# A change to a kernel

A Trainium2 kernel in raw Bass. Each change is traced through the code before it is run; then its result is given, and at the end why.

## The inputs

From the reference program:

~~~python
D_MODEL = 1024
BATCH = 1
SEQ = 256
DEPTH = 2
CTX_LEN = 256
GRID_W = 64
HEAD_DIM = 64
A_Q_HEADS = 6
A_KV_HEADS = 2
F_GROUPS = 4
F_GROUP_CH = 64
C_Q_HEADS = 6
C_KV_HEADS = 2
WINDOW = 128
Q_BLOCK = 128
ROPE_THETA = 10000.0
AXIS_ROT = HEAD_DIM // 2
D_FF = -(-8 * D_MODEL // (3 * 256)) * 256
NORM_EPS = 1e-6
NEG_INF = -1e30
Q_A_W = A_Q_HEADS * HEAD_DIM
KV_A_W = A_KV_HEADS * HEAD_DIM
F_W = F_GROUPS * F_GROUP_CH
Q_C_W = C_Q_HEADS * HEAD_DIM
KV_C_W = C_KV_HEADS * HEAD_DIM
IN_WIDTH = Q_A_W + 2 * KV_A_W + F_W + Q_C_W + 2 * KV_C_W
MIX_WIDTH = Q_A_W + F_W + Q_C_W
RMS_EPS = 1e-6
N_BRANCH = 3
A_HEADS = 6
A_WIDTH = A_HEADS * HEAD_DIM
A_BLOCK = 256
A_TOPK = 3
A_QCHUNK = 32
B_HEADS = 6
B_WIDTH = B_HEADS * HEAD_DIM
B_KV_DIM = HEAD_DIM
B_TOPK = 256
B_IDX_HEADS = 4
B_IDX_DIM = HEAD_DIM
B_QCHUNK = 128
C_GROUPS = ((128, 1), (512, 4), (2048, 16))
C_SLOTS = 4
C_HEADS = C_SLOTS * len(C_GROUPS)
C_WIDTH = C_SLOTS * HEAD_DIM
C_BLOCK = 128
def setup_inputs(seed=0):
    out = dict(first_inputs(seed))
    for name, value in second_inputs(seed + 1).items():
        if name != "x":
            out[name + "_2"] = value
    return out
def setup_inputs(seed=0):
    import zlib
    import numpy as np
    out = dict(_drawn_inputs(seed))
    spreads = {}
    factors = {'b_ada': 2.869,
     'g_mix': 3.531,
     'q_norm': 8.0,
     'k_norm': 8.0,
     'sink': 8.0,
     'norm_g_2': 3.952,
     'final_norm_g_2': 2.824}
    for name, (base, spread) in spreads.items():
        noise = np.random.default_rng([zlib.crc32(name.encode()), seed]).standard_normal(out[name].shape)
        drawn = base * np.exp(spread * noise) if base else spread * noise
        out[name] = jnp.asarray(drawn.astype(out[name].dtype))
    for name, factor in factors.items():
        out[name] = (out[name] * factor).astype(out[name].dtype)
    return out
~~~

## The kernel

This version passes the check below. Parts that the changes do not touch are left out, as marked.

~~~python
from contextlib import ExitStack
import numpy as np
import concourse.bass as bass
from concourse import mybir
ALU = mybir.AluOpType
ACT = mybir.ActivationFunctionType
AX = mybir.AxisListType
F32 = mybir.dt.float32
F32R = mybir.dt.float32r
P = 128
D = 1024
KC = D // P
# ... lines 13 to 15 left out
DEPTH = 2
# ... lines 17 to 27 left out
SPLIT = 2
SBUF_BASE = 16384
class Count:
    def __init__(self):
        self.n = {}
    def next(self, sem, k=1):
        self.n[id(sem)] = self.n.get(id(sem), 0) + k
        return self.n[id(sem)]
    def now(self, sem):
        return self.n.get(id(sem), 0)
FIRST_BLOCKS = [
# ... lines 39 to 68 left out
def proj_jobs(blocks, tiles, kv_tiles=()):
# ... lines 70 to 83 left out
def build_program(nc, a, consts, out):
    ctx = ExitStack()
    with ctx:
# ... lines 87 to 124 left out
        qkg = sb("qkg", [P, 2, DEPTH, HD])
# ... lines 126 to 172 left out
        psum = ctx.enter_context(nc.psum_tensor("psum", [P, 8, 512], F32))
# ... lines 174 to 182 left out
        def norm_banks(step, l, stream):
            if step == "norm2":
                return (5, 6, 7, 3) if l else (4, 5, 3, 2)
            if stream == 1:
                return (5, 6, 7, 3) if step == "norm1" else (5, 6, 7, 4)
            if step == "norm1" and l == 1:
                return (4, 5, 6, 7)
            return (5, 6, 7, 2) if step == "norm1b" and l == 0 else (5, 6, 7, 3)
        def row_order(step, l):
            found = []
            for a_, b_ in [X, C] if step == "norm1" or (step == "norm1b" and l == 0) else [X]:
                if (step, l) == ("norm2", 1):
                    found.append([(a_, 0), (b_, 0), (a_, 1), (b_, 1)])
                elif step == "norm1b" or (step, l) == ("final", 1):
                    found.append([(a_, 0), (b_, 0), (a_, 1), (a_, None), (b_, 1), (b_, None)])
                elif (step, l) == ("norm1", 1):
# ... lines 199 to 208 left out
        def from_act(step, l, s):
            return (3,) if (step, l, s) == ("norm1", 1, 0) else (1, 3)
        def rows_place(step, l, s, kk):
            if (step, l) == ("norm1", 0):
                return 4 * (kk // 2) + 2 * s + kk % 2 + 1
            return 4 * s + kk + 1
        def splits_beside(step, l, second=None):
            done = slot_of(ada_slots(l) - 1, *beside_slots(l)) // 2 + 1
            return {done: (1, 1), (done + 2 if second is None else second): (2, 0)}
# ... lines 218 to 224 stand in the diff
        gains_loaded = sem("gains_loaded")
        masks_loaded = sem("masks_loaded")
        unit_loaded = [sem(f"unit_loaded{i}") for i in range(RING)]
# ... lines 228 to 248 left out
        xnT_done = sem("xnT_done")
        hT_ready = sem("hT_ready")
        hTh_ready = sem("hTh_ready")
# ... lines 252 to 255 left out
        resid_ready = sem("resid_ready")
# ... lines 257 to 280 left out
        gated = sem("gated")
# ... lines 282 to 303 left out
        dve_chain = sem("dve_chain")
        pool_chain = sem("pool_chain")
        act_chain = sem("act_chain")
        X, C = (0, 1), (2, 3)
        program = [("ada", 0), ("norm1", 0), ("proj1", 0), ("att1", 0), ("wout1", 0), ("norm1b", 0), ("ffn", 0),
                   ("norm1", 1), ("proj1", 1), ("att1", 1), ("wout1", 1), ("norm1b", 1), ("ffn", 1)]
        for l in range(DEPTH):
            program += [("norm2", l), ("proj2", l), ("gates2", l), ("att2", l), ("merge2", l), ("wout2", l)]
        program += [("final", 1)]
        def tiles_of(l):
            return X + C if l == 0 else X
        def jobs1(l):
            return proj_jobs(FIRST_BLOCKS, tiles_of(l), () if l == 0 else C)
# ... lines 317 to 325 left out
        def pairs_first(l):
            found = []
            streams = [(X, 0, 512)] + ([(C, 256, 512)] if l == 0 else [])
# ... lines 329 to 370 left out
        for step, l in program:
# ... lines 372 to 439 left out
        for step, l in program:
            if step in ("ada", "att1"):
                for n, (la, b) in enumerate(ADA_HEAD if step == "ada" else ADA_BESIDE[l]):
# ... lines 443 to 445 left out
                    if step == "ada" and n in (0, 3):
                        pieces = FIRST_BLOCKS[0]["pieces"]
                        done = (half_used, 1) if n == 0 else (group_done, len(tiles_of(l)))
# ... lines 449 to 457 left out
            if step in ("wout1", "wout2"):
                tiles = tiles_of(l) if step == "wout1" else X
# ... lines 460 to 577 left out
        def _(pe):
# ... lines 579 to 583 left out
            def bank(b):
                if b in freed:
                    pe.wait_ge(*freed.pop(b))
# ... lines 587 to 630 left out
            def turn_sums(l):
# ... lines 632 to 634 left out
                for n in range(2):
                    if l == 0:
                        pe.wait_ge(resid_ready, 8 + 2 * (n + 1))
                    else:
                        pe.wait_ge(evac_dve, c.now(evac_dve) - 1 + n)
                    for kk, b in enumerate(norm_banks("norm2", l, 0)):
# ... lines 641 to 645 left out
                        if n == 1:
                            mm.then_inc(xnT_done, 1)
                            freed[b] = (hT_ready, row0[0] + kk + 1)
            def turn_normed(pairs):
                pe.wait_ge(xn_ready, xn0[0] + 4)
                for kk in pairs:
# ... lines 652 to 656 left out
                    mm.then_inc(xnT_done, 1)
# ... lines 658 to 662 left out
                turn_rows("norm1", 0, 0, tiles=(0,))
# ... lines 664 to 666 left out
                turn_rows("norm1", 0, 0, tiles=(1,))
# ... lines 668 to 678 left out
                    turn_rows("norm1", 0, 1, (0, 1), by_tile=False)
# ... lines 680 to 682 left out
                        (1, 1): lambda: turn_rows("norm1", 0, 1, (2, 3), by_tile=False)}
# ... lines 684 to 693 left out
            def turn_rows(step, l, s, pairs=range(KC // 2), tiles=(0, 1), by_tile=True):
                order = [(n, kk) for n in tiles for kk in pairs]
                if not by_tile:
                    order = [(n, kk) for kk in pairs for n in tiles]
                for n, kk in order:
                    pe.wait_ge(diag_ready, diag0[0] + 2 * s + n + 1)
                    b = norm_banks(step, l, s)[kk]
                    o = bank(b) if n == 0 else ps[b]
                    for x in range(2):
                        k = 2 * kk + x
# ... lines 704 to 706 left out
                    if n == 1:
                        mm.then_inc(xnT_done, 1)
                        freed[b] = (hT_ready, row0[0] + rows_place(step, l, s, kk))
            def norm(streams, step, l):
                row0[0], diag0[0] = c.now(hT_ready), c.now(diag_ready)
                c.next(hT_ready, 4 * streams)
                c.next(diag_ready, 2 * streams)
# ... lines 714 to 726 left out
            def wide(us, groups, w, free, between=None, ring=WIDE, order=None, in_front={}, fresh=None):
                banks, arrived = [], 0
                for hf, n in order or [(hf, n) for hf in range(2) for n in range(len(groups))]:
# ... lines 730 to 740 left out
                    for k in range(4):
                        if (hf, n, k) in in_front:
                            in_front[hf, n, k]()
                        if fresh and n % 2 == 0:
                            rows_at(*fresh, n // 2, 4 * hf + k)
# ... lines 746 to 750 left out
                    if (hf, n) == (0, len(groups) - 1):
                        mm.then_inc(half_used, 1)
                        if between:
                            between()
# ... lines 755 to 764 left out
            def proj(blocks, jobs, ring, fresh):
                order, in_front = None, {}
                if fresh == ("norm1", 0):
                    in_front = start_between()
                if fresh == ("norm1", 1):
                    order = [(0, 0), (0, 1), (1, 0), (0, 2), (0, 3), (1, 1), (1, 2), (1, 3)]
                    in_front = {(0, 2): lambda: turn_rows("norm1", 1, 1, by_tile=False)}
                pj[0] = 0
                ready = []
                nq = 0
                def turn_roped(leave=0):
                    while len(ready) > leave:
                        v, slot, lo, chunks = ready.pop(0)
                        pe.wait_ge(roped_ready, v)
                        for c0 in range(0, chunks, 4):
                            turn(min(4, chunks - c0), lambda n: roped[:, slot, lo + P * (c0 + n):lo + P * (c0 + n) + P])
                def between_halves(b):
                    if blocks is SECOND_BLOCKS:
                        turn_roped(1 if b == 1 else 0)
                    elif b == 2:
                        turn_roped(2)
                    if blocks is SECOND_BLOCKS and b in AGAIN:
                        turn_normed(AGAIN[b])
                    if blocks is SECOND_BLOCKS and b - 1 in INDEX_AT:
# ... lines 789 to 797 stand in the diff
                    first = fresh == ("norm1", 0) and b == 0
                    wide(FIRST_UNITS if first else (unit[0], unit[0] + 1),
                         [(lambda n, at=at + P * t: (hTh[:, n, at:at + P], hTl[:, n, at:at + P]), lo, hi)
# ... lines 801 to 807 stand in the diff
                            n_roped[0] += 1
                            ready.append((n_roped[0], nq % 2, lo, 5 if blk.get("dup") else (hi - lo) // P))
                            nq += 1
                turn_roped()
            n_roped = [0]
            def attention(steps, second, beside, vals_ready):
# ... lines 814 to 842 left out
                def values(u):
# ... lines 844 to 854 left out
                    if u["n"] == 1:
                        freed[at] = (gated, u["gate1"]) if second else (mix_split, u["pair"] + 1)
# ... lines 857 to 899 left out
            def wout(tiles, lhs, merged=False, in_last={}):
# ... lines 901 to 909 left out
            def ffn(l):
                tiles = tiles_of(l)
# ... lines 912 to 947 left out
                                    turn_rows("norm1b", l, 1, by_tile=False)
# ... lines 949 to 1005 left out
            for step, l in program:
# ... lines 1007 to 1011 left out
                        turn_rows(step, l, 0, by_tile=step == "norm1b")
# ... lines 1013 to 1020 left out
                if step == "att1":
# ... lines 1022 to 1024 left out
                    pe.wait_ge(tp_evac, c.now(tp_evac))
                    attention(att[step, l], False, paced(beside_first(l), *beside_slots(l)), c.now(evac_act))
                if step == "gates2":
                    ready2[0] = c.now(evac_act)
# ... lines 1029 to 1032 left out
                if step == "att2":
                    if l == 0:
                        pe.wait_ge(masks_rounded, 2)
                    pe.wait_ge(tp_evac, c.now(tp_evac))
                    attention(att[step, l], True, merge_gates(), ready2[0])
                if step == "wout1":
                    pe.wait_ge(mix_split, pairs_until("att1", l))
                    pe.wait_ge(mixT_ready, c.now(mixT_ready))
                    in_last = {}
                    if l == 0:
                        norm(2, "norm1b", 0)
                        in_last = {(1, 3, 2): lambda: turn_rows("norm1b", 0, 0, by_tile=False)}
                    wout(tiles_of(l), lambda n, t: mixT(n, P * t, P * t + P, False), in_last=in_last)
# ... lines 1046 to 1060 left out
        def _(act):
# ... lines 1062 to 1068 left out
            def norm_rows(s, step, l):
                for t, hf in row_order(step, l)[s]:
                    if hf is not None:
# ... lines 1072 to 1075 left out
                        continue
                    c.next(rstd_ready)
            n_split, n_used, passed = [0], [0], [1]
            def split_ahead(ahead=SPLIT):
                while n_split[0] < min(n_used[0] + ahead, barriers[passed[0]]):
                    w = n_split[0]
                    u, m, _, _ = splits[w]
                    act.wait_ge(*loaded(u))
                    if w >= SPLIT:
                        act.wait_ge(*splits[w - SPLIT][2:])
                    act.activation(wh[:, w % SPLIT, 0:m], raw[:, u % RING, 0:m], ACT.Copy).then_inc(hi_ready, 1)
                    n_split[0] += 1
# ... lines 1088 to 1098 left out
            def proj(blocks, jobs, first, l=0):
                pj[0] = 0
                ring = WIDE if first else PJ
                def root(t):
                    return 1.0 if first else rstd[:, t if l else 2 + t:t + 1 if l else 3 + t]
                ready, fresh = [], []
                nq = 0
                def keep_roped(entry):
                    chunk, t, lo, chunks = entry
                    n = 4 * P if first else SEQ
                    view = qkT[:, 0:(8 if first else 25) * n].rearrange("p (c n) -> p c n", n=n)
                    for c0 in range(0, chunks, 4):
                        m = min(4, chunks - c0)
                        at = chunk + lo // P + c0
                        evac_turn(view[:, at:at + m, P * t:P * t + P], m)
                for b, blk in enumerate(blocks):
                    n_used[0] += 1
                    split_ahead()
# ... lines 1117 to 1125 stand in the diff
                            n_used[0] += 1
                            split_ahead()
                        if blk["kind"] == "qk":
# ... lines 1129 to 1131 left out
                            if blk["norm"]:
                                act.wait_ge(group_done, c.now(group_done) + 1)
# ... lines 1134 to 1136 left out
                            fresh.append((blk["chunk"], t, lo, 5 if blk.get("dup") else (hi - lo) // P))
                            nq += 1
                        else:
# ... lines 1140 to 1148 stand in the diff
                            for hf in range(2):
                                half = slice(512 * hf, 512 * hf + 512)
# ... lines 1151 to 1157 stand in the diff
            n_qk = [0]
            def attention(steps, splits_at, second, four_at=()):
                gate = 0
                def keep_gate():
# ... lines 1162 to 1165 left out
                    n_used[0] += 1
# ... lines 1167 to 1187 left out
                def lead(j):
# ... lines 1189 to 1192 left out
                    if second:
                        act.wait_ge(gated, u["gate1"])
# ... lines 1195 to 1199 left out
                for i in range(len(steps) + behind):
                    if i in splits_at:
                        ahead, lift = splits_at[i]
                        passed[0] += lift
                        split_ahead(ahead)
# ... lines 1205 to 1218 left out
                    if second:
                        split_ahead()
# ... lines 1221 to 1232 left out
            def norm(streams, which, l, step):
                done, row0 = c.now(xnT_done), c.now(hT_ready)
                c.next(xnT_done, 4 * streams)
                c.next(hT_ready, 4 * streams)
                def lead_rows(s, pairs):
                    for kk in pairs:
                        act.wait_ge(xnT_done, done + 4 * s + kk + 1)
                        o = ps[norm_banks(step, l, s)[kk]]
                        for x in range(2):
                            k = 2 * kk + x
                            h, i = hTh[:, k, SEQ * s:SEQ * s + SEQ], o[:, SEQ * x:SEQ * x + SEQ]
                            act.activation(h, i, ACT.Identity, bias=mod[:, l, 3 * which, k, s:s + 1],
                                           scale=scl[:, l, which, k, s:s + 1]).then_inc(hTh_ready, 1)
                        if kk in from_act(step, l, s):
                            if s and kk in from_act(step, l, 0):
                                act.wait_ge(hT_ready, row0 + rows_place(step, l, 0, kk))
# ... lines 1249 to 1266 left out
                for s in range(streams):
                    split_ahead(1 + s)
                    norm_rows(s, step, l)
                    split_ahead(1 + s)
# ... lines 1271 to 1273 left out
                    if step == "norm1" and s == 0:
                        split_ahead(2)
                    lead_rows(s, (2, 3))
                split_ahead()
            turned0 = [0]
            def lead_pairs(pairs, banks, at, scale):
                for kk in pairs:
                    act.wait_ge(xnT_done, turned0[0] + kk + 1)
                    for x in range(2):
                        k = 2 * kk + x
                        act.activation(hTh[:, k, at:at + SEQ], ps[banks[kk]][:, SEQ * x:SEQ * x + SEQ], ACT.Copy,
                                       scale=scale(k)).then_inc(hTh_ready, 1)
            def lead_normed(l, pairs):
                lead_pairs(pairs, AGAIN_BANKS, 0, lambda k: cols[:, 48 + 8 * l + k:49 + 8 * l + k])
            def norm2(l):
# ... lines 1289 to 1295 left out
                turned0[0] = c.now(xnT_done)
                c.next(xnT_done, 8)
                c.next(hT_ready, 8)
                banks = norm_banks("norm2", l, 0)
                split_ahead(1)
                for t, hf in ((0, 0), (1, 0), (0, 1)) if l else ((0, 0), (0, 1)):
                    sums(t, hf)
                if l == 0:
                    split_ahead()
                lead_pairs((0, 1), banks, SEQ, lambda k: gain(l, k))
                split_ahead()
# ... lines 1307 to 1321 left out
            def ffn(l):
                nt = len(tiles_of(l))
                f0, g0, _ = ffn_first[l]
                a0 = c.now(actv_ready)
# ... lines 1326 to 1352 left out
                n_used[0] += 33
            for step, l in program:
                if step == "norm1":
                    norm(2, 0, l, step)
                if step == "norm1b":
                    norm(len(tiles_of(l)) // 2, 1, l, step)
                if step == "norm2":
                    norm2(l)
# ... lines 1361 to 1367 stand in the diff
                    attention(att[step, l], splits_beside(step, l), False,
                              [slot_of(ada_slots(l) + n, *beside_slots(l)) for n in range(2 * n_four(l))])
                if step in ("wout1", "wout2"):
                    tiles = tiles_of(l) if step == "wout1" else X
                    for hf in range(2):
                        for t in tiles:
                            rows_from[t] = [*rows_from[t][:hf], (evac_dve, c.next(evac_dve)), *rows_from[t][hf + 1:]]
                    c.next(group_done, 2 * len(tiles))
                    for n in range(4):
                        n_used[0] += 1
                        if n < 3:
                            split_ahead()
                if step == "gates2":
                    pj[0] = 0
                    for k in range(4):
                        evac_group(gsil[:, 2 * k:2 * k + 2, :].rearrange("p c n -> p (c n)"), (0, 512), ACT.Silu,
                                   ring=WIDE)
                        n_used[0] += 1
                        split_ahead(1 if k == 3 else 2)
                if step == "att2":
                    attention(att[step, l], {}, True)
                if step == "merge2":
                    for p in range(4):
# ... lines 1391 to 1395 left out
                        n_used[0] += 1
                        if p:
                            lead_merged(p - 1)
                        split_ahead()
                    lead_merged(3)
                if step == "ffn":
                    ffn(l)
                    for t in tiles_of(l):
                        rows_from[t] = [(resid_ready, c.next(resid_ready)) for _ in range(2)]
        @block.vector
        def _(dve):
# ... lines 1407 to 1414 left out
            n_split, n_used, passed = [0], [0], [1]
            def split_ahead(ahead=SPLIT):
                while n_split[0] < min(n_used[0] + ahead, barriers[passed[0]]):
                    rest(splits[n_split[0]][0], 0)
                    n_split[0] += 1
# ... lines 1420 to 1445 left out
            def ada_keep(la, b, at=2):
# ... lines 1447 to 1462 left out
                elif b in (3, 9):
                    n, g0 = b // 6, (16, 32)[b // 6]
                    own(dve.scalar_tensor_tensor(
# ... lines 1466 to 1485 stand in the diff
                for la, b in blocks:
                    ada_take(la, b, BESIDE)
                    yield
                    ada_keep(la, b, BESIDE)
                    yield
                    if la == 0 and b // 2 in (2, 5):
                        gate_keep(1, b // 2, b % 2, BESIDE)
# ... lines 1493 to 1498 stand in the diff
                        hi = hTh[:, 2 * kk:2 * kk + 2, at]
                        if kk in from_act(step, l, s):
                            slot = hval[:, 1 + kk // 2, :]
                            c.next(hTh_ready, 2)
# ... lines 1503 to 1509 stand in the diff
                                dve.tensor_scalar(slot[:, SEQ * x:SEQ * x + SEQ], p_[:, SEQ * x:SEQ * x + SEQ],
# ... lines 1511 to 1516 stand in the diff
                    rows(0, (0, 1))
                    ada_take(*ADA_HEAD[2], 1)
                    ada_keep(*ADA_HEAD[2])
                    make_diag(1)
# ... lines 1521 to 1534 stand in the diff
                    rows(s, (0, 1))
                    if step == "norm1" and s == 0:
                        split_ahead(2)
                    if (step, l, s) == ("norm1b", 0, 0):
                        in_norm.pop()()
                    rows(s, (2, 3))
                    split_ahead(2)
            def low_pairs(pairs, banks, at, scale):
                for kk in pairs:
                    dve.wait_ge(hTh_ready, c.next(hTh_ready, 2))
                    for x in range(2):
                        k = 2 * kk + x
                        ins = dve.scalar_tensor_tensor(
                            out=hTl[:, k, at:at + SEQ], in0=ps[banks[kk]][:, SEQ * x:SEQ * x + SEQ], scalar=scale(k),
                            in1=hTh[:, k, at:at + SEQ].bitcast(F32), op0=ALU.mult, op1=ALU.subtract)
                    own(ins, hT_ready)
            def low_normed(l, pairs):
# ... lines 1552 to 1557 stand in the diff
                low_pairs((2, 3), banks, SEQ, lambda k: gain(l, k))
                c.next(rstd_ready, 2)
                if l:
                    return
# ... lines 1562 to 1574 left out
                    hms_ready)
            def proj(blocks, jobs, first, l):
                nq = 0
                n_normed = sum(blocks[b].get("norm", False) for b, _, _, _ in jobs)
# ... lines 1579 to 1587 stand in the diff
                        if t == 1 and not first:
                            n_used[0] += 1
                            split_ahead()
                        if b >= 7:
                            next(picks)
                        continue
# ... lines 1594 to 1596 left out
                    dve.wait_ge(evac_act, c.now(evac_act))
# ... lines 1598 to 1615 left out
                    if roped_in:
                        table = (rope1 if first else rope2)[:, t, 64:128]
# ... lines 1618 to 1625 left out
                    if first:
# ... lines 1627 to 1646 left out
                        else:
                            own(ins, roped_ready)
                    tps[0] += 2 if blk.get("dup") else 1
# ... lines 1650 to 1657 stand in the diff
                                                       ALU.mult))
                            index_part(*INDEX_AT[b])
            tps = [0]
# ... lines 1661 to 1666 left out
            def attention(steps, second, splits_at, beside=None):
# ... lines 1668 to 1693 left out
                def gate(j):
                    u = steps[j]
                    if u["n"] == 1:
                        dve.wait_ge(evac_act, gsil_kept[0])
                        dve.wait_ge(pv_done, u["step"] + 1)
                        own(dve.tensor_tensor(mixv[:, u["pair"] % 2, :], ps[OUT][:, 0:SEQ],
                                              gsil[:, u["chunk"], :], ALU.mult), gated)
                n, gates_split = len(steps), 0
                for i in range(n + 5):
# ... lines 1703 to 1716 left out
                    if i in splits_at:
                        ahead, lift = splits_at[i]
                        passed[0] += lift
                        split_ahead(ahead)
                    if second:
                        while gates_split < GATES_BY[min(max(i - 1, 0), 18)]:
                            gates_split += 1
                            n_used[0] += 1
                            c.next(group_done)
                            c.next(evac_act)
                        split_ahead()
            def beside_first(l):
                yield from ada_beside(ADA_BESIDE[l])
                for n in range(n_four(l)):
# ... lines 1731 to 1736 left out
            gsil_kept = [0]
            def group_bank(ring):
                dve.wait_ge(group_done, c.next(group_done))
# ... lines 1740 to 1750 stand in the diff
            def wout(tiles, gated):
                pj[0] = 0
                for hf in range(2):
# ... lines 1754 to 1762 stand in the diff
                            in_norm.append(lambda: deliver(3, 1, gated))
                            continue
                        deliver(t, hf, gated)
                    n_used[0] += 1
                    if hf == 0:
                        split_ahead()
            def ffn(l):
                tiles = tiles_of(l)
                nt = len(tiles)
                f0, g0, d0 = ffn_first[l]
                s0, p0, a0, y0 = c.now(silu_ready), c.now(prod_done), c.now(actv_ready), c.now(ysum_done)
# ... lines 1774 to 1789 left out
                def add_down(i, j):
                    for n, t in enumerate(tiles):
# ... lines 1792 to 1810 left out
                    two(3, j)
                def gated_down(tiles_):
                    for n in tiles_:
# ... lines 1814 to 1819 stand in the diff
                            dve.tensor_tensor(y, ps[DOWN_LAST[x]][:, :], gates[:, t // 2, 1, half], ALU.mult)\
                                .then_inc(ysum_done, 1)
                            if t in C:
                                c.next(resid_ready)
                                continue
                            dve.wait_ge(ysum_done, y0 + 18 * nt + x + 1)
                            own(dve.tensor_tensor(r, r, y, ALU.add), resid_ready)
# ... lines 1827 to 1833 left out
                def gate_sums(n0, n1):
                    for t in tiles[n0:n1]:
# ... lines 1836 to 1845 left out
                n_used[0] += 33
                gated_down(range(2))
                if nt == 4:
                    split_ahead(1)
# ... lines 1850 to 1855 left out
                if l == DEPTH - 1:
# ... lines 1857 to 1880 left out
            def merge(l):
# ... lines 1882 to 1887 left out
                for p in range(4):
                    for n, br in enumerate(MERGE_BRANCHES):
                        if n == 2:
                            n_used[0] += 1
# ... lines 1892 to 1899 left out
                    split_ahead()
# ... lines 1901 to 1908 left out
            for step, l in program:
                if step == "ada":
                    start_up()
                if step == "norm1":
# ... lines 1913 to 1918 left out
                if step == "norm1b":
                    norm(len(tiles_of(l)) // 2, 1, l, step)
# ... lines 1921 to 1924 left out
                if step == "proj1":
                    proj(FIRST_BLOCKS, jobs1(l), True, l)
                    c.next(group_done, len(jobs1(l)))
                if step == "proj2":
# ... lines 1929 to 1933 left out
                    proj(SECOND_BLOCKS, jobs2, False, l)
                    c.next(group_done, len(jobs2))
                if step == "gates2":
                    for n in range(len(GATE_UNITS)):
# ... lines 1938 to 1940 left out
                        n_used[0] += 1
                        split_ahead(1 if n == 3 else 2)
# ... lines 1943 to 1945 left out
                if step == "att2":
                    gsil_kept[0] = c.now(evac_act)
                    attention(att[step, l], True, {})
                if step == "wout1":
                    wout(tiles_of(l), True)
# ... lines 1951 to 1959 left out
        def _(pool):
# ... lines 1961 to 1966 left out
            def add_gated():
                for n in range(4):
                    t, half = C[n // 2], slice(512 * (n % 2), 512 * (n % 2) + 512)
                    pool.wait_ge(ysum_done, 76 + n + 1)
                    pool.tensor_tensor(resid[:, t, half], resid[:, t, half], scr[:, t, half], ALU.add)\
                        .then_inc(resid_ready, 1)
            def inv_sqrt(step, l):
                for n, order in enumerate(row_order(step, l)):
                    if n and step == "norm1" and l:
                        add_gated()
                    for t, hf in order:
                        if hf is None:
                            continue
                        pool.wait_ge(row_squares, c.next(row_squares))
                        if hf == 0:
                            pool.tensor_scalar(ss[:, t, 0:1], ss[:, t, 0:1], EPS, None, ALU.add).then_inc(pool_chain, 1)
                            pool.wait_ge(pool_chain, c.next(pool_chain))
                            continue
# ... lines 1985 to 1987 left out
                            .then_inc(rstd_ready, 1)
            def both_roots():
                def chain(ins):
# ... lines 1991 to 2000 stand in the diff
                    e, q = ss[:, t, 0:1], ss[:, 2 + t, 0:1]
                    pool.wait_ge(row_squares, c.next(row_squares, 2 + t))
                    chain(pool.tensor_scalar(e, e, ss[:, t, 1:2], EPS, ALU.add, ALU.add))
# ... lines 2004 to 2012 left out
            def proj(blocks, jobs, first):
                nq = 0
                n_normed = sum(blocks[b].get("norm", False) for b, _, _, _ in jobs)
                for b, t, lo, hi in jobs:
                    blk = blocks[b]
                    c.next(evac_act)
                    if blk["kind"] != "qk":
                        continue
                    s = nq % 2
                    src = rs[:, s, lo:hi]
                    nh = (hi - lo) // HD
                    if blk["norm"]:
                        if nq == 0:
                            head_roots(0, nh)
                        if nq + 1 < n_normed:
                            head_roots(nq + 1, (jobs[nq + 1][3] - jobs[nq + 1][2]) // HD)
                    if t in X:
                        if blk["norm"]:
                            pool.wait_ge(hnormed, c.next(hnormed))
                        else:
                            pool.wait_ge(evac_act, c.now(evac_act))
                            if nq >= 2:
                                pool.wait_ge(roped_ready, nr[0] - 1)
                        table = (rope1 if first else rope2)[:, t, 0:64]
                        v = src.rearrange("p (h d) -> p h d", d=HD)
                        w = rcos[:, s, lo:hi].rearrange("p (h d) -> p h d", d=HD)
                        pool.tensor_tensor(w, v, table.unsqueeze(1).broadcast_to([P, nh, HD]), ALU.mult)\
                            .then_inc(rcos_ready, 1)
                        c.next(rcos_ready)
                    elif blk["norm"]:
                        c.next(hnormed)
                    nq += 1
                    nr[0] += 1
# ... lines 2046 to 2053 left out
            for step, l in program:
                if step == "norm1":
# ... lines 2056 to 2059 left out
                    else:
                        pool.wait_ge(resid_ready, 8)
                        pool.memset(gates[:, 0, :, :], 0.0).then_inc(bias_zeroed, 1)
                if step == "norm1b":
                    inv_sqrt(step, l)
                    rows[0] += 2 * len(tiles_of(l))
                    pool.wait_ge(hT_ready, rows[0])
                    pool.memset(scr[:, 0:len(tiles_of(l)), :], 0.0).then_inc(yzero, 1)
# ... lines 2068 to 2071 left out
                if step == "proj1":
                    proj(FIRST_BLOCKS, jobs1(l), True)
                if step == "proj2":
                    proj(SECOND_BLOCKS, jobs2, False)
# ... lines 2076 to 2086 left out
                if step in ("wout1", "wout2"):
                    c.next(evac_dve, 2 * len(tiles_of(l) if step == "wout1" else X))
# ... lines 2089 to 2147 left out
~~~

## The check

Each version is built for the chip and then run in the instruction-level simulator with its race detector on. The run must end, and the outputs must be finite and agree with the reference within bounds. A version can fail by a data race, a semaphore race, a deadlock, NaN or inf, wrong values, a read of memory that it has not written, or a refusal by the build. The simulator fills memory that was never written with NaN and refuses most reads of bytes that still belong to an earlier tile.

## Change 1, to the kernel above

~~~diff
--- before.py
+++ after.py
@@ -218,7 +218,7 @@
         def n_four(l):
             return 4 if l == 0 else 2
         def beside_slots(l):
-            return ada_slots(l) + 2 * n_four(l), 2 * (6 * len(tiles_of(l)) + 4) - 3
+            return ada_slots(l) + 2 * n_four(l), 2 * (6 * len(tiles_of(l)) + 4) - 3 * l
         def ada_slots(l):
             return sum(3 if la == 0 and b // 2 in (2, 5) else 2 for la, b in ADA_BESIDE[l])
         consts_loaded = sem("consts_loaded")
@@ -789,9 +789,10 @@
                         index_scores(*INDEX_AT[b - 1])
                 def turns_in_front(b):
                     if blocks is SECOND_BLOCKS:
-                        return {(1, 1): turn_roped} if b == 1 else {}
-                    return {(1, 1): lambda: turn_roped(3), (1, 2): lambda: turn_roped(2)} if b == 1 else \
-                        {(1, 2): turn_roped}
+                        return {}
+                    if b == 1:
+                        return {(1, 1): lambda: turn_roped(3), (1, 2): lambda: turn_roped(2)}
+                    return {(0, 1): lambda: turn_roped(4), (1, 2): turn_roped}
                 at = SEQ if blocks is SECOND_BLOCKS else 0
                 for b, blk in enumerate(blocks):
                     mine = [j for j in jobs if j[0] == b]
@@ -801,7 +802,8 @@
                           for _, t, lo, hi in mine], width(blk["pieces"]), evac_act,
                          lambda b=b: between_halves(b), ring, *((order, in_front, fresh) if b == 0 else
                                                                 (None, turns_in_front(b))))
-                    turn_roped()
+                    if fresh != ("norm1", 1) or b != 1:
+                        turn_roped()
                     unit[0] = FIRST_UNITS[1] + 1 if first else unit[0] + 2
                     if blk["kind"] == "qk":
                         for _, t, lo, hi in mine:
@@ -1117,9 +1119,13 @@
                     mine = [j for j in jobs if j[0] == b]
                     if not first and b in AGAIN:
                         lead_normed(l, AGAIN[b])
+                    if not first and b == 1:
+                        keep_roped(ready.pop(0))
                     for n, (_, t, lo, hi) in enumerate(mine):
                         if not first and b == 0:
                             act.wait_ge(rstd_ready, c.next(rstd_ready))
+                        if first and l and (b, n) == (0, 3):
+                            split_ahead(3)
                         if n == 2:
                             while ready:
                                 keep_roped(ready.pop(0))
@@ -1140,9 +1146,11 @@
                             v = (v1 if first else v2)[:, t, blk["off"]:blk["off"] + hi - lo]
                             evac_group(v, (0, hi - lo), ring=ring, scale=root(t))
                     if len(mine) == 2:
+                        n_used[0] += 1
+                        if b == 1:
+                            split_ahead()
                         while ready:
                             keep_roped(ready.pop(0))
-                        n_used[0] += 1
                         split_ahead()
                     if not first and b == 1:
                         for t in X:
@@ -1151,7 +1159,7 @@
                                 act.activation(xn2[:, t, half], (resid if l else xn2)[:, t, half], ACT.Copy,
                                                scale=root(t)).then_inc(xn_ready, 1)
                     ready, fresh = fresh, []
-                    while len(ready) > (2 if len(mine) == 4 else 0):
+                    while len(ready) > (2 if len(mine) == 4 or b == 0 else 0):
                         keep_roped(ready.pop(0))
                 while ready:
                     keep_roped(ready.pop(0))
@@ -1361,7 +1369,7 @@
                 if step == "final":
                     norm_rows(0, step, l)
                 if step == "proj1":
-                    proj(FIRST_BLOCKS, jobs1(l), True)
+                    proj(FIRST_BLOCKS, jobs1(l), True, l)
                 if step == "proj2":
                     proj(SECOND_BLOCKS, jobs2, False, l)
                 if step == "att1":
@@ -1466,20 +1474,20 @@
                         out=scl[:, la, n, :, :], in0=mod[:, la, k, :, :], scalar=1.0,
                         in1=cols[:, g0 + 8 * la:g0 + 8 * la + 8].unsqueeze(2).broadcast_to([P, KC, 2]),
                         op0=ALU.add, op1=ALU.mult), mod_ready)
-            def make_diag(s):
-                for t in (2 * s, 2 * s + 1):
+            def make_diag(s, tiles=(0, 1)):
+                for t in [2 * s + n for n in tiles]:
                     dve.wait_ge(rstd_ready, c.next(rstd_ready))
                     dve.tensor_scalar(diag[:, t, :], ident[:, :], rstd[:, t:t + 1], None, ALU.mult)\
                         .then_inc(diag_ready, 1)
             def start_up():
                 make_diag(0)
                 ada_take(*ADA_HEAD[0], 0)
+                split_ahead(1)
                 dve.wait_ge(setup_pe, 2)
                 link(dve.tensor_copy(bcols[:, :], ps[4][:, 64:160]))
                 link(dve.tensor_copy(cols[:, 16:72], ps[4][:, 0:56]))
                 own(dve.tensor_tensor(cols[:, 64:72], cols[:, 64:72], cols[:, 48:56], ALU.mult), cols_ready)
                 ada_keep(*ADA_HEAD[0], 0)
-                split_ahead(1)
                 ada_take(*ADA_HEAD[1], 1)
                 ada_keep(*ADA_HEAD[1])
             def ada_beside(blocks):
@@ -1493,6 +1501,8 @@
                         yield
             in_norm = []
             def norm(streams, which, l, step):
+                done = c.now(xnT_done)
+                c.next(xnT_done, 4 * streams)
                 def rows(s, pairs):
                     at = slice(SEQ * s, SEQ * s + SEQ)
                     for kk in pairs:
@@ -1503,7 +1513,7 @@
                             dve.wait_ge(hval_ready, c.next(hval_ready, 2))
                         else:
                             slot = hval[:, 0, :]
-                            dve.wait_ge(hTh_ready, c.next(hTh_ready, 2))
+                            dve.wait_ge(xnT_done, done + 4 * s + kk + 1)
                             p_ = ps[norm_banks(step, l, s)[kk]]
                             for x in range(2):
                                 k = 2 * kk + x
@@ -1511,6 +1521,7 @@
                                                   scl[:, l, which, k, s:s + 1], mod[:, l, 3 * which, k, s:s + 1],
                                                   ALU.mult, ALU.add).then_inc(dve_chain, 1)
                             dve.wait_ge(dve_chain, c.next(dve_chain, 2))
+                            dve.wait_ge(hTh_ready, c.next(hTh_ready, 2))
                         own(dve.tensor_tensor(hTl[:, 2 * kk:2 * kk + 2, at], slot.rearrange("p (k n) -> p k n", k=2),
                                               hi.bitcast(F32), ALU.subtract), hT_ready)
                 if (step, l) == ("norm1", 0):
@@ -1521,14 +1532,16 @@
                     rows(1, (0,))
                     ada_take(*ADA_HEAD[3], 2)
                     rows(1, (1,))
+                    split_ahead(2)
                     ada_keep(*ADA_HEAD[3], 5)
-                    split_ahead(2)
                     rows(0, (2, 3))
                     rows(1, (2, 3))
                     return
                 for s in range(streams):
+                    if (step, l) == ("norm1b", 1):
+                        make_diag(s, (1,))
                     split_ahead(1)
-                    if (step, l, s) != ("norm1b", 0, 0):
+                    if step == "norm1" or s:
                         make_diag(s)
                     if step == "norm1" and s == 0:
                         in_norm.pop()()
@@ -1552,6 +1565,7 @@
                 low_pairs(pairs, AGAIN_BANKS, 0, lambda k: cols[:, 48 + 8 * l + k:49 + 8 * l + k])
             def norm2(l):
                 banks = norm_banks("norm2", l, 0)
+                c.next(xnT_done, 8)
                 split_ahead(1)
                 low_pairs((0, 1), banks, SEQ, lambda k: gain(l, k))
                 split_ahead()
@@ -1579,9 +1593,11 @@
                 for b, t, lo, hi in jobs:
                     blk = blocks[b]
                     c.next(evac_act)
-                    if t == 0 or (t == 1 and first):
+                    if t == 0 or (t == 1 and (first or b == 0)):
                         n_used[0] += 1
                         split_ahead()
+                    if first and l and (b, t) == (0, 2):
+                        split_ahead(3)
                     if t == 0 and not first and b in AGAIN:
                         low_normed(l, AGAIN[b])
                     if blk["kind"] != "qk":
@@ -1650,8 +1666,9 @@
                     tp_of[s] = tps[0]
                     nq += 1
                     if t == 1 and not first:
-                        n_used[0] += 1
-                        split_ahead()
+                        if b:
+                            n_used[0] += 1
+                            split_ahead()
                         if b in INDEX_AT:
                             if b == 3:
                                 link(dve.tensor_scalar(iw16[:, :, :], v2[:, :, SV_IW:SV_IW + 4], IDX_SCALE, None,
@@ -1740,11 +1757,13 @@
                 b = ring[pj[0] % len(ring)]
                 pj[0] += 1
                 return ps[b]
-            def deliver(t, hf, gated):
+            def deliver(t, hf, gated, between=None):
                 o = group_bank(WIDE)
                 r = resid[:, t, 512 * hf:512 * hf + 512]
                 if gated:
                     link(dve.tensor_tensor(wtmp, o[:, :], gates[:, t // 2, 0, 512 * hf:512 * hf + 512], ALU.mult))
+                    if between:
+                        between()
                     own(dve.tensor_tensor(r, r, wtmp, ALU.add), evac_dve)
                 else:
                     own(dve.tensor_tensor(r, o[:, :], r, ALU.add), evac_dve)
@@ -1754,9 +1773,13 @@
                     n_used[0] += 1
                     if hf == 0:
                         split_ahead()
-                    if hf == 1:
+                    early_root = gated and len(tiles) == 2
+                    if hf == 1 and not early_root:
                         split_ahead()
                     for t in tiles:
+                        if hf == 1 and t == 1 and early_root:
+                            deliver(t, hf, gated, lambda: make_diag(0, (0,)))
+                            continue
                         if hf == 1 and t == 2:
                             make_diag(0)
                         if hf == 1 and t == 3:
@@ -1814,6 +1837,8 @@
                         t = tiles[n]
                         for hf in range(2):
                             x = 2 * n + hf
+                            if l == DEPTH - 1 and x == 1:
+                                split_ahead(1)
                             half = slice(512 * hf, 512 * hf + 512)
                             dve.wait_ge(down_done, d0 + 20 * nt + x + 1)
                             y, r = scr[:, t, half], resid[:, t, half]
@@ -1991,10 +2016,10 @@
                     ins.then_inc(pool_chain, 1)
                     pool.wait_ge(pool_chain, c.next(pool_chain))
                 pool.wait_ge(gains_loaded, 32)
+                pool.wait_ge(resid_ready, 8 + 4)
                 for t in X:
                     for hf in range(2):
                         half = slice(512 * hf, 512 * hf + 512)
-                        pool.wait_ge(resid_ready, 8 + 2 * t + hf + 1)
                         pool.tensor_tensor(xn2[:, t, half], resid[:, t, half], grow[:, 0, half], ALU.mult)\
                             .then_inc(gained, 1)
                 for t in X:
~~~

### Trace

1. Hunks in diff order.
 - `beside_slots`: the second value for l=0 goes from 2*28-3 = 53 to 56. For l=1 it stays 2*16-3 = 29.
 - PE `turns_in_front`: second-stage entries go. First-stage blocks other than 0 and 1 gain `(0, 1): turn_roped(4)`.
 - PE after block 1 of `("norm1", 1)`: `turn_roped()` is dropped.
 - ACT `proj`: an early `keep_roped` at b=1, `split_ahead(3)` at (0,3), a split before the keeps, and two entries left after b=0. The call now passes l.
 - DVE `make_diag` takes tiles. `start_up` and `norm1` 0 move splits (`hi_ready`, wh).
 - DVE `norm` waits on `xnT_done` before the PSUM read and on `hTh_ready` after it. `norm2` counts 8 on `xnT_done`.
 - DVE `proj`: `n_used` is moved for b=0, and `split_ahead(3)` is added.
 - DVE `deliver`/`wout`: `diag` of tile 0 is made between the multiply and the add.
 - DVE `gated_down`: an extra `split_ahead(1)`.
 - Pool `both_roots`: one wait for `resid_ready` 12.

2. Beside slots. Only l=0 changes. Block counts of steps and the body of `slot_of` are left out. The value 56 equals 2*(24+4), and the DVE loop is `range(n + 5)`. If n is 24, the loop has room for 28 pairs. The functions that place ACT, PE and DVE work share this value, so they move together as far as printed. Nothing further can be read here.

3. Does PE order still meet ACT order in first-stage l=1? Block 0 has four groups by its `order`. Let its units be U and U+1. ACT at b=0 has `n_used` = U+1, so it splits through U+2. At n=2 it has U+2 and splits through U+3. At n=3, `split_ahead(3)` reaches w=U+4, which waits for split U+2, freed by the first half of block 1. ACT has then not drained group 3. If block 1 has two groups, PE needs two WIDE banks, already drained. Splits U+2 and U+3 exist. So PE finishes that half. A four-group block 1 on a four-bank ring would wait for group 3 for ever, so the count matters. The block tables are left out.

4. Which count fits the leave numbers? With two groups, `(1, 2)` never fires and `(1, 1)` turns e0, leaving e1, e2, e3. With block 1 of kind qk, two entries are appended: five. At block 2, `(0, 1): turn_roped(4)` turns e1. `between_halves` with b==2 then turns down to two, so e2 and e3 go. The final `turn_roped()` takes the others. ACT keeps e0 and e1 at the end of b=0, e2 and e3 after its block-1 groups, and the last two later. The orders agree.

5. Does the delayed e1 close a cycle? PE reaches block 2 (0,1) with banks drained before ACT starts waiting for e1. It also needs split U+4. ACT made it at n=3, and DVE makes its half at `(b, t) == (0, 2)`, before job 2. DVE job 3 needs roped slot 1, free after e1 is turned, so DVE must not owe U+4 at that point, and it does not. Block 2's second half needs U+5: ACT splits it after its block-1 drains and before keeping e2. PE turns e2 and e3 before that half. ACT's drain of the second block-1 job follows e3, itself freed by e1. No cycle remains under the two-group reading.

6. l=0 first stage: after block 1 everything is turned, four entries are appended, and `turn_roped(4)` at (0,1) does nothing. The old behaviour stays.

7. Second stage. Block 0 leaves two entries. PE `between_halves(1)` turns one and the end of block 1 turns the other. ACT pops e0 at b=1 after its `split_ahead`, then drains, splits, then pops e1. The e0 wait needs only the first half of block 1, whose split was made during b=0, and banks already drained. DVE raises `n_used` at t=0 and t=1 for b=0 and skips the later increment through `if b:`. The total is still two per block.

8. `make_diag` in `deliver`. At hf=1, t=1 DVE waits for one `rstd_ready`. Row order for norm1b l=1 is (0,0), (1,0), (0,1), then (1,1). The first three need only deliveries already finished, and Pool raises `rstd_ready` after (0,1). ACT's last `split_ahead()` in wout, before the rows, needs the first unit of hf=1, which PE can finish without DVE. `norm` then makes tile 1 only, and `if step == "norm1" or s` skips the repeat. Two diag increments, tile 0 first. For norm1b l=0, s=0 is skipped as before. The dropped `split_ahead` delays unit N+4, which wout (N to N+3) does not use.

9. `xnT_done` counts on DVE. PE raises 4 per stream in each norm and 4+4 in norm2. DVE now adds `4 * streams` and 8, the 8 ahead of the `if l: return`. Stream s, pair kk waits `done + 4*s + kk + 1`, the same number as ACT uses. The `hTh_ready` counter advances two per pair in both branches, in unchanged order.

10. Is the early read of `scl` and `mod` safe? `hTh_ready` used to stand behind ACT's use of them. They are written by DVE itself through `own`. The Trainium skill's VectorE page says a same-engine read after write needs a semaphore. The body of `own` is left out. The line `c.next(resid_ready)` for C tiles suggests that `own` counts its semaphore for a wait of its own. If it waits, the order holds; this stays a risk.

11. PSUM bank in that same hunk. ACT reads `ps[norm_banks(...)[kk]]` after `xnT_done`, and DVE now reads the same bank after the same value. Nothing orders these two reads. The PSUM page of the Trainium skill counts two engines reading one bank and quadrant together as a collision. As memory accesses they are read against read, so no data hazard arises. PE reuses the bank only after `hT_ready`, raised by the subtract that now follows both the DVE reads and `hTh_ready`. `hval` slot 0 is DVE's own. Whether the check counts simultaneous reads is not shown.

12. Split moves in `start_up` and `norm1` 0. DVE waits earlier for `hi_ready`. ACT's deciding order lies partly in omitted lines. The extra split at x=1 of the last ffn needs the unit that ACT splits at the head of norm2, and its slot's previous user is a finished down unit. No wait on DVE is seen there.

13. Pool wait 12. ffn 0 gives eight increments (four DVE, four Pool), ffn 1 four more. 12 is reachable, and it covers each former value 9 to 12. DVE's four adds do not need `gained` in printed lines.

14. Weighing. The slot and split arithmetic fits together, and the delayed turn is matched by an early third split on both engines. The riskiest new access is DVE's PSUM read beside ACT's. The data side is closed by `dve.wait_ge(xnT_done, done + 4 * s + kk + 1)` and the later `hTh_ready` wait. What remains is the read-read bank conflict, then the unseen wait in `own`, then a hang in hidden orders. The forecast is a pass with moderate confidence.

Verdict before the run: it passes the check (chance of passing: 66 in 100).

### Result

The version failed with a data race.

~~~text
PsumBankConflict: PSUM bank conflict (core 0): DVE READ(psum) and the earlier Activation READ(psum) both use PSUM bank 5, partitions 0-31, and nothing orders them: the earlier instruction is Activation instruction #7 and engine DVE is only synchronized with Activation instructions through #6.
Prior Instruction I-9528 : ACT Activation wait:S[xnT_done]>=1 out=[dt.float32r@hTh_51_set:[[4096, 128], [1, 256]]] in=[dt.float32@psum_set+2560:[[4096, 128], [1, 256]], dt.float32@mod_72_set:[[192, 128], [1, 1]], dt.float32@scl_73_set:[[64, 128], [1, 1]], 0] func=ActivationFunctionType.Identity  update:S[hTh_ready]++1
Current Instruction I-11365 : DVE TensorScalarPtr wait:S[xnT_done]>=1 out=[dt.float32@work_58_set:[[5376, 128], [1, 256]]] in=[dt.float32@psum_set+2560:[[4096, 128], [1, 256]], dt.float32@scl_73_set:[[64, 128], [1, 1]], dt.float32@mod_72_set:[[192, 128], [1, 1]]] op0=AluOpType.mult reverse0=False op1=AluOpType.add reverse1=False apply_transpose=False is_tensor_scalar_addr=False is_scalar_tensor_tensor=False is_tensor_tensor_scan=False negate_second_output=False  update:S[dve_chain]++1
~~~

## Trying a fix

Step 11 found this fault. In DVE `rows`, `dve.wait_ge(xnT_done, done + 4 * s + kk + 1)` equals ACT's own wait, so at value 1 DVE I-11365 and ACT I-9528 read bank 5 unordered. `hTh_ready`, raised by both ACT reads, must precede DVE's reads; the xnT counts then go.

~~~diff
--- before.py
+++ after.py
@@ -1502,6 +1502,4 @@
             in_norm = []
             def norm(streams, which, l, step):
-                done = c.now(xnT_done)
-                c.next(xnT_done, 4 * streams)
                 def rows(s, pairs):
                     at = slice(SEQ * s, SEQ * s + SEQ)
@@ -1514,5 +1512,5 @@
                         else:
                             slot = hval[:, 0, :]
-                            dve.wait_ge(xnT_done, done + 4 * s + kk + 1)
+                            dve.wait_ge(hTh_ready, c.next(hTh_ready, 2))
                             p_ = ps[norm_banks(step, l, s)[kk]]
                             for x in range(2):
@@ -1522,5 +1520,4 @@
                                                   ALU.mult, ALU.add).then_inc(dve_chain, 1)
                             dve.wait_ge(dve_chain, c.next(dve_chain, 2))
-                            dve.wait_ge(hTh_ready, c.next(hTh_ready, 2))
                         own(dve.tensor_tensor(hTl[:, 2 * kk:2 * kk + 2, at], slot.rearrange("p (k n) -> p k n", k=2),
                                               hi.bitcast(F32), ALU.subtract), hT_ready)
@@ -1566,5 +1563,4 @@
             def norm2(l):
                 banks = norm_banks("norm2", l, 0)
-                c.next(xnT_done, 8)
                 split_ahead(1)
                 low_pairs((0, 1), banks, SEQ, lambda k: gain(l, k))
~~~

Both ACT reads of a pair now complete before DVE touches that bank, in every norm and stream, and the same wait still guards the subtract's read of `hTh`. ACT waits for no DVE product of the same pair in printed lines, as before the change. The remaining risk lies in the moved splits, the 56 beside slots and the delayed turn, which the first message may have hidden. A pass is somewhat more likely than not. Chance of passing: 70 in 100.

The patched version passed the check.

The run confirms that the moved `hTh_ready` wait removes the conflict, and that the rest of the change passes with it; the patched version was not run on a chip. The patch cures the fault. It gives up the overlap of DVE's PSUM reads with ACT's, so that hunk of the change is gone. The moved splits, the 56 and the delayed turn passed only together, and no run tested one alone.

## Why change 1 failed

The Trainium skill's PSUM page decides the case: two different engines that access one bank and quadrant at once collide, reads against reads included. Before the change, the `hTh_ready` wait in front of `dve.tensor_scalar` protected these lines, because ACT increments it once per half and DVE counted two. By that page a chip would be harmed if the accesses coincide, with `PSUM_COLLISION`, status 1004 and wrong data for the readers.

The trace in hindsight. Step 11 went wrong, and step 14 carried it on. Step 11 found the pair of reads and cited the collision rule. It then set the rule aside with "As memory accesses they are read against read, so no data hazard arises" and "Whether the check counts simultaneous reads is not shown". The first assumed that only a write can harm. The second is true of the check as printed, which does not name bank conflicts, but it was no ground for a pass: the rule just cited already covers two reads.

Step 14 still listed the read-read bank conflict first among what remained, but forecast a pass all the same. The two waits it named order DVE's PSUM reads after PE's writes and the subtract after ACT's writes of `hTh`. Neither orders DVE's PSUM reads against ACT's.

Step 10's concern, the earlier read of `scl` and `mod`, was not reported by the run. The patched version puts those reads back behind `hTh_ready`.

To carry over. When a change moves a wait past a PSUM read, or swaps it for an earlier semaphore, list every engine that touches that bank and quadrant after the same event. Two reads of one bank and quadrant by different engines need an order just as a read and a write do.
